# A change to a kernel

A Trainium2 kernel in raw Bass. Each change is traced through the code before it is run; then its result is given, and at the end why.

## The inputs

From the reference program:

~~~python
D_MODEL = 1024
BATCH = 1
SEQ = 512
DEPTH = 1
CHUNK = 64
PLE_DIM = 256
POOL_WIDTH = D_MODEL // 4
POOL_GROUPS = 4
POOL_GROUP_DIM = POOL_WIDTH // POOL_GROUPS
POOL_WINDOWS = (2, 4, 8, 16)
ATTN_HEAD_DIM = 64
ATTN_HEADS = (3 * D_MODEL // 8) // ATTN_HEAD_DIM
ATTN_WIDTH = ATTN_HEADS * ATTN_HEAD_DIM
N_PREV_CHUNKS = 8
BAND_CHUNKS = N_PREV_CHUNKS + 1
REL_CLIP = 128
SSM_WIDTH = D_MODEL - POOL_WIDTH - ATTN_WIDTH
SSM_GROUP_DIM = 16
SSM_GROUPS = SSM_WIDTH // SSM_GROUP_DIM
SSM_STATE = 64
MIX_WIDTH = POOL_WIDTH + ATTN_WIDTH + SSM_WIDTH
IN_PROJ_WIDTH = POOL_WIDTH + 3 * ATTN_WIDTH + SSM_WIDTH
N_EXPERTS = 16
N_EXPERT_GROUPS = 4
EXPERTS_PER_GROUP = N_EXPERTS // N_EXPERT_GROUPS
TOP_K = 2
D_EXPERT = D_MODEL // 4
DN_ALPHA = (2 * DEPTH) ** 0.25
DN_BETA = (8 * DEPTH) ** -0.25
NORM_EPS = 1e-5
kernel_name = 'hybrid_pool_chunkattn_s5_grouped_moe'
~~~

The reference program's inputs, by name, type and shape:

~~~text
x: float32 [1, 512, 1024]
p: float32 [1, 1, 512, 256]
w_in: float32 [1, 1024, 1792]
w_out: float32 [1, 1024, 1024]
w_pool: float32 [1, 4, 64, 64]
pool_scale: float32 [1, 256]
rel_bias: float32 [1, 6, 257]
ssm_a_re: float32 [1, 24, 64]
ssm_a_im: float32 [1, 24, 64]
ssm_log_dt: float32 [1, 24]
ssm_b_re: float32 [1, 24, 64, 16]
ssm_b_im: float32 [1, 24, 64, 16]
ssm_c_re: float32 [1, 24, 16, 64]
ssm_c_im: float32 [1, 24, 16, 64]
ssm_d: float32 [1, 384]
w_glu: float32 [1, 384, 384]
b_glu: float32 [1, 384]
g_pool: float32 [1, 256]
g_attn: float32 [1, 384]
g_ssm: float32 [1, 384]
ln1_g: float32 [1, 1024]
ln1_b: float32 [1, 1024]
ln2_g: float32 [1, 1024]
ln2_b: float32 [1, 1024]
w_router: float32 [1024, 16]
router_bias: float32 [16]
w_exp_gate: float32 [1, 16, 1024, 256]
w_exp_up: float32 [1, 16, 1024, 256]
w_exp_down: float32 [1, 16, 256, 1024]
w_ple_gate: float32 [1, 1024, 1024]
w_ple_proj: float32 [1, 256, 1024]
~~~

## The kernel

This version passes the check below. Parts that the changes do not touch are left out, as marked.

~~~python
from contextlib import ExitStack
import numpy as np
import concourse.bass as bass
from concourse import mybir
F32 = mybir.dt.float32
F32R = mybir.dt.float32r
I32 = mybir.dt.int32
ALU = mybir.AluOpType
ACT = mybir.ActivationFunctionType
AX = mybir.AxisListType
P = 128
D = 1024
T = 512
NT = T // P
KD = D // P
POOL_W, ATT_W, SSM_W = 256, 384, 384
IN_W = POOL_W + 3 * ATT_W + SSM_W
HEADS, HD = 6, 64
# ... lines 19 to 41 left out
NG = Q + G
C_ARE, C_AIM, C_LDT = 0, NG, 2 * NG
C_BRE = 3 * NG
C_BIM = C_BRE + NG * GD
C_CA = C_BIM + NG * GD
C_CB = C_CA + G * GD
SSM_COLS = C_CB + G * GD
V_D, V_BG, V_GAIN, V_PS, V_RB, V_RC = 0, 3, 6, 14, 16, 32
VEC_COLS = 38
FIRST_K = (0, 1, 2, 4, 6, KD)
QK_ORDER = (("q", 0), ("q", 1), ("q", 2), ("k", 0), ("k", 1), ("k", 2))
QK_BANKS = (3, 4, 5, 6, 1, 2)
POOL_BANKS = (7, 0)
# ... lines 55 to 61 stand in the diff
GLU_BANKS = (1, 2, 4)
PROB_AT = {0: 0, 2: 128, 3: 512, 1: 1024}
SCORE_AT = ({0: (1, 0), 2: (1, 128), 3: (2, 0), 1: (3, 0)},
            {0: (4, 0), 2: (4, 128), 3: (5, 0), 1: (3, 256)})
WO_SPLIT = (5, 6, 7, 0, 1)
MIX_AT = ((0, 1), (5, 6, 7), (2, 3, 4))
WO_AT = ((2, 1, 6), (7, 0, 3))
PG_AT, PP_AT = (2, 7), (1, 0)
PG_FIRST, PG_ORDER = (0, 1, 2), (5, 6, 7, 4, 3)
B_ROUTER, B_COUNT = 6, 3
B_TOK, B_GU, B_ACT, B_DN = (4, 5), (3, 6), (7, 0), (1, 2)
OH_BANKS = ((3, 6), (7, 0), (1, 2), (4, 5))
PT_AT = {0: 0, 1: 512, 3: 896, 2: 1024}
PT_BANKS = (0, 6, 3)
PT_UNITS = [((0,), 0, 512), ((1, 3), 512, 512), ((2,), 1024, 256)]
def trunk(nc, io, out):
    with ExitStack() as ctx:
# ... lines 79 to 83 left out
        RA = sb("region_a", [P, 14336])
# ... lines 85 to 87 left out
        RF = sb("region_f", [P, 4096])
        RG = sb("region_g", [P, 4096])
# ... lines 90 to 98 left out
        ln_mv = sb("ln_mv", [P, NT, 2])
        ln_rs = sb("ln_rs", [P, NT, 2])
        att_mx = sb("att_mx", [P, HEADS, NT])
        att_sm = sb("att_sm", [P, HEADS, NT])
# ... lines 103 to 105 left out
        w_ssm = RA[:, O_SSM:O_SSM + KD * 384].rearrange("p (k n) -> p k n", k=KD)
        w_q = RA[:, O_Q:O_Q + KD * 384].rearrange("p (k n) -> p k n", k=KD)
        w_k = RA[:, O_K:O_K + KD * 384].rearrange("p (k n) -> p k n", k=KD)
        w_v = RA[:, O_V:O_V + KD * 384].rearrange("p (k n) -> p k n", k=KD)
        w_up = RA[:, O_PL:O_PL + KD * 256].rearrange("p (k n) -> p k n", k=KD)
        prob = RA[:, 0:7680].rearrange("p (r n) -> p r n", r=HEADS)
        w_glu = RA[:, 12288:13440].rearrange("p (k n) -> p k n", k=3)
# ... lines 113 to 135 left out
        rbias = RF[:, 0:1536].rearrange("p (h n) -> p h n", h=HEADS)
        rot = RF[:, 1536:3096].rearrange("p (r q c) -> p r q c", r=2, q=Q)
        decay = RF[:, 3096:3864]
        xh = RF[:, :].rearrange("p (t d) -> p t d", t=NT)
# ... lines 140 to 142 left out
        probT = [home.rearrange("p (r n) -> p r n", r=2) for home in (RG[:, 0:2560], RA[:, 0:2560], RA[:, 2560:5120])]
# ... lines 144 to 164 left out
        sq2 = RA[:, 9216:10240].rearrange("p (r n) -> p r n", r=2)
        ebuf = [RA[:, 0:6144], RB[:, 0:6144], RA[:, 6144:12288], RC[:, 0:6144]]
# ... lines 167 to 173 left out
        pg_hi = over("ple_gate_upper", KD * D, A0 + 4 * 6144)
        pg_lo = over("ple_gate_lower", KD * D, C0)
        H_AT = (A0 + 4 * 4096, R0, R0 + 4 * 2048, B0 + 4 * 6144)
        h_hi = [over(f"hidden_upper{t}", D, H_AT[t]) for t in range(NT)]
        h_lo = [over(f"hidden_lower{t}", D, H_AT[t] + 4 * D) for t in range(NT)]
        gu_lo = [over(f"gate_up_lower{b}", 2 * KD * DE, E0[b]) for b in range(4)]
        wg_hi = over("glu_upper", 3 * SSM_W, A0 + 4 * 7680)
        wg_lo = over("glu_lower", 3 * SSM_W, A0 + 4 * 12288)
# ... lines 182 to 184 left out
        dn_lo = [over(f"down_lower{b}", 2 * D, E0[b] + 4 * 4096) for b in range(4)]
# ... lines 186 to 190 left out
        wo_hi = {k: over(f"out_upper{k}", D, at) for k, at in
                 ((0, A0), (1, A0 + 4 * D), (5, A0 + 4 * 2 * D), (6, A0 + 4 * 3 * D), (7, H0 + 4 * 6144))}
        wo_lo = {k: over(f"out_lower{k}", D, B0 + 4 * D * k) for k in WO_SPLIT}
# ... lines 194 to 204 left out
        bank = [ctx.enter_context(nc.psum_tensor(f"bank{i}", [P, 512], F32)) for i in range(8)]
# ... lines 206 to 209 left out
        h_d = dram("h_scratch", (T, D))
        inv_d = dram("slot_scratch", (SLOT_TILES * P, 2), I32)
        zero_d = dram("zero_scratch", (P, D))
        ye_d = dram("expert_scratch", (2 * T, D))
# ... lines 214 to 231 left out
        y_one = RA[:, 6144:8192].rearrange("p (t d) -> p t d", t=2)
        t_iota = RH[:, 7168:7168 + T]
        onehot = [over(f"onehot{i}", T, C0 + 4 * (8192 + i * T)) for i in range(LATE)]
        yl_hi = [over(f"late_upper{i}", D, B0 + 4 * (2 * i * D)) for i in range(LATE)]
        yl_lo = [over(f"late_lower{i}", D, B0 + 4 * ((2 * i + 1) * D)) for i in range(LATE)]
# ... lines 237 to 239 left out
        io_o = sb("io_o", [P, OVER])
        wgt = sb("wgt", [P, 2, NT])
        S = {n: sem(n) for n in (
            "xw_hi_set xw_lo_set x_in4 wq_in wo_hi_set wo_lo_set pe_mix wpg0_in x_in0 x_in1 x_in2 x_in3 wqk_in wv_in wup_in small_in par_in rb_in gp_in wglu_in rc_in "
            "wo_in wpg_in wpp_in ln_in xh_in "
            "const_set dve_step act_step gp_step uT_done qk_done pool_in_done v_done rates_in bx_ready bxT_done "
            "kern_in kern_done rot_ready xrot_done "
            "u_out u_back m0_in s_ready s_moved y_evac y_out y_back yin_ready gelu_done glu_lo_set glu_sig ssm_done "
            "pool_ready pool_mixed pe_u pe_qk pe_pool pe_v pe_bxT pe_kern pe_x pe_s pe_pt pe_pv pe_pm pe_y "
            "pe_glu s_read s_max p_exp p_norm pt_evac pv_evac sq_done sq_added pe_sq rms_sqrt x_scaled wo_read pe_wo "
            "ang trig rt_by_token sel_ready gu_hi_set gu_lo_set z_ready ln_sqrt h_ready pe_hT hT_evac h_out0 h_out1 h_out2 h_out3 pe_rt sig_rt pe_cnt slots_ready inv_put "
            "inv_back tok_ready ye_zero ple_hi_set ple_lo_set pe_pg pe_pp ple_sig ple_done "
            "e_in0 e_in1 e_in2 e_in3 hg_in0 hg_in1 hg_in2 hg_in3 ye_out0 ye_out1 ye_out2 ye_out3 pe_hgT hgT_evac pe_gu silu_done a_ready "
            "pe_aT aT_evac pe_dn ye_evac yh_set yl_set y2_in "
            "o_vec o_in o_hg o_act o_pe o_out o_round aT_hi dn_hi_set dn_lo_set "
            "y_in0 y_in1 y_in2 y_in3 o_acc z2_ready one_added var2_done o_dve out_st").split()}
        block = ctx.enter_context(nc.Block())
        w_in_v = io["w_in"].rearrange("(p k) n -> p k n", k=KD)
        eg_v = io["w_exp_gate"].rearrange("e (p k) n -> e p (k n)", k=KD)
        eu_v = io["w_exp_up"].rearrange("e (p k) n -> e p (k n)", k=KD)
        ed_v = io["w_exp_down"].rearrange("e (p k) n -> e p (k n)", k=2)
        @block.sync
        def _(sp):
            def load(dst, src, signal):
                sp.dma_start(dst, src).then_inc(S[signal], 16)
            xv = io["xT"].rearrange("(p k) t -> p k t", k=KD)
            for i in range(5):
                ks = slice(FIRST_K[i], FIRST_K[i + 1])
                load(xT[:, ks, :], xv[:, ks, :], f"x_in{i}")
                load(w_ssm[:, ks, :], w_in_v[:, ks, POOL_W + 3 * ATT_W:IN_W], f"x_in{i}")
            load(w_q, w_in_v[:, :, POOL_W:POOL_W + ATT_W], "wq_in")
            load(par[:, C_BRE:SSM_COLS], io["ssm_par"][:, C_BRE:SSM_COLS], "par_in")
# ... lines 272 to 274 left out
            load(w_v, w_in_v[:, :, POOL_W + 2 * ATT_W:POOL_W + 3 * ATT_W], "wv_in")
            sp.wait_ge(S["rot_ready"], 2)
            sp.dma_start(zero_d, RH[:, 3072:3072 + D]).then_inc(S["ye_zero"], 16)
# ... lines 278 to 291 left out
            load(w_glu, io["w_glu"].rearrange("(k p) n -> p k n", p=P), "wglu_in")
# ... lines 293 to 301 left out
            sp.wait_ge(S["s_read"], HEADS)
            load(xh, io["x"].rearrange("(t p) d -> p t d", p=P), "xh_in")
# ... lines 304 to 322 left out
            for t in range(NT):
                sp.wait_ge(S["h_ready"], t + 1)
                sp.dma_start(h_d[t * P:(t + 1) * P, :], xh[:, t, :]).then_inc(S[f"h_out{t}"], 16)
# ... lines 326 to 354 left out
            sp.wait_ge(S["y_in0"], 32)
# ... lines 356 to 370 left out
            for t in range(NT - 1):
                sp.wait_ge(S["o_dve"], t + 1)
                sp.dma_start(out[t * P:(t + 1) * P, :], xh[:, t, :]).then_inc(S["out_st"], 16)
            for half in range(2):
                cols = slice(half * 512, half * 512 + 512)
                sp.wait_ge(S["o_dve"], NT + half)
                sp.dma_start(out[(NT - 1) * P:NT * P, cols], xh[:, NT - 1, cols]).then_inc(S["out_st"], 16)
            sp.wait_ge(S["out_st"], 16 * (NT + 1))
        @block.gpsimd
        def _(gp):
            n = [0]
            def link(ins):
                n[0] += 1
                ins.then_inc(S["gp_step"], 1)
                gp.wait_ge(S["gp_step"], n[0])
# ... lines 386 to 413 left out
            while m < NC:
# ... lines 415 to 428 left out
                link(g.tensor_tensor(orr, orr, t, ALU.subtract))
# ... lines 430 to 443 left out
            gp.wait_ge(S["pool_in_done"], 2)
# ... lines 445 to 459 left out
            g.tensor_tensor(a, a, plT, ALU.subtract).then_inc(S["pool_ready"], 1)
# ... lines 461 to 464 left out
            def scale_x(t):
                g.tensor_scalar(xh[:, t, :], xh[:, t, :], ALPHA, None, ALU.mult).then_inc(S["x_scaled"], 1)
# ... lines 467 to 485 left out
            def gather(dst, idx, signal):
                gp.indirect_dma_start(out=dst, out_offset=None, in_=h_d,
                                      in_offset=bass.IndirectOffsetOnAxis(ap=idx, axis=0),
                                      bounds_check=T - 1, oob_is_err=False).then_inc(S[signal], 16)
            def scatter(idx, src, signal):
                gp.indirect_dma_start(out=ye_d, out_offset=bass.IndirectOffsetOnAxis(ap=idx, axis=0),
                                      in_=src, in_offset=None,
                                      bounds_check=2 * T - 1, oob_is_err=False).then_inc(S[signal], 16)
# ... lines 494 to 512 left out
            gp.wait_ge(S["y_in0"], 32)
            for t in range(2, NT):
                gp.dma_start(xh[:, t, :], yv[t, 0], accum_op=ALU.add).then_inc(S[f"y_in{t}"], 16)
            with gp.If(n_over > 0):
# ... lines 517 to 519 left out
                gp.wait_ge(S["one_added"], 1)
                for c in range(2 * NT):
                    gp.dma_start(ye_d[c * P:(c + 1) * P, :], zero_d).then_inc(S["o_acc"], 16)
                gp.wait_ge(S["o_acc"], 16 * 2 * NT)
# ... lines 524 to 533 left out
                for k in range(2):
                    for t in range(NT):
                        gp.dma_start(xh[:, t, :], yv[t, k], accum_op=ALU.add).then_inc(S["o_acc"], 16)
                    gp.wait_ge(S["o_acc"], 16 * NT * (3 + k))
        @block.scalar
        def _(ac):
            a = nc.scalar
            n = [0]
            def link(ins):
                n[0] += 1
                ins.then_inc(S["act_step"], 1)
                ac.wait_ge(S["act_step"], n[0])
# ... lines 546 to 556 left out
            for i in range(3):
                ac.wait_ge(S[f"x_in{2 + i}"], 32)
                k = slice(2 + 2 * i, 4 + 2 * i)
                a.activation(ux_hi[:, 2 * i * T:2 * (i + 1) * T].rearrange("p (k t) -> p k t", k=2), xT[:, k, :], ACT.Copy).then_inc(S["xw_hi_set"], 1)
                a.activation(uw_hi[:, 2 * i * SSM_W:2 * (i + 1) * SSM_W].rearrange("p (k n) -> p k n", k=2), w_ssm[:, k, :],
                             ACT.Copy).then_inc(S["xw_hi_set"], 1)
            ac.wait_ge(S["wq_in"], 16)
            a.activation(qw_hi[:].rearrange("p (k n) -> p k n", k=6), w_q[:, 2:KD, :], ACT.Copy).then_inc(S["xw_hi_set"], 1)
            ac.wait_ge(S["small_in"], 32)
            for m in range(2):
                link(a.activation(ps_gain[:, m:m + 1], vec[:, V_PS + m:V_PS + m + 1], ACT.Copy, scale=gain(m)))
            ac.wait_ge(S["par_in"], 16)
            link(a.activation(par[64:P, C_CA:C_CB], par[64:P, C_CA:C_CB], ACT.Copy, scale=-1.0))
            link(a.activation(par[:, C_CB:SSM_COLS], par[:, C_CB:SSM_COLS], ACT.Copy, scale=-1.0))
            a.activation(cp[:, :, 0, :], par[:, C_CA:C_CB].rearrange("p (g h) -> p g h", g=G), ACT.Copy).then_inc(S["kern_in"], 1)
            for m in range(3):
                ac.wait_ge(S["pe_u"], m + 1)
                a.activation(uT[:, m, :].rearrange("p (j c) -> p j c", j=CH),
                             bank[m][:].rearrange("p (c j) -> p j c", j=CH), ACT.Copy).then_inc(S["uT_done"], 1)
# ... lines 576 to 578 left out
            def qk_copy(n):
                name, m = QK_ORDER[n]
                ac.wait_ge(S["pe_qk"], n + 1)
                a.activation((qT if name == "q" else kT)[:, m, :], bank[QK_BANKS[n]][:], ACT.Copy).then_inc(S["qk_done"], 1)
            def pool_copy(m):
                ac.wait_ge(S["pe_pool"], m + 1)
                a.activation(plT[:, m, :], bank[POOL_BANKS[m]][:], ACT.Copy).then_inc(S["pool_in_done"], 1)
            ac.wait_ge(S["wqk_in"], 16)
            a.activation(kw_hi[:].rearrange("p (k n) -> p k n", k=6), w_k[:, 2:KD, 0:P], ACT.Copy).then_inc(S["xw_hi_set"], 1)
# ... lines 588 to 594 left out
            a.activation(b_st[0:64], bb[0:64, 0, Q:NG, :], ACT.Copy).then_inc(S["kern_in"], 1)
            a.activation(b_st[64:P], bb[64:P, 1, Q:NG, :], ACT.Copy).then_inc(S["kern_in"], 1)
            qk_copy(3)
            for k in range(6):
                ac.wait_ge(S["pe_bxT"], k + 1)
                r, q = k // 3, 4 * (k % 3)
                a.activation(bxT[:, r, q:q + 4, :], bank[BXT_BANKS[k]][:].rearrange("p (q s) -> p q s", q=4),
                             ACT.Copy).then_inc(S["bxT_done"], 1)
            def exps(h):
                ac.wait_ge(S["s_max"], h + 1)
                for i in range(NT):
                    o, w = PROB_AT[i], (i + 1) * P
                    blk = prob[:, h, o:o + w]
                    last = a.activation(blk, blk, ACT.Exp, bias=att_mx[:, h, i:i + 1],
                                        accum_out=att_sm[:, h, i:i + 1])
                    if i < NT - 1:
                        link(last)
                last.then_inc(S["p_exp"], 1)
            pool_copy(0)
            for m, w in ((0, 4), (1, 2)):
                ac.wait_ge(S["pe_kern"], m + 1)
                a.activation(kern[:, 4 * m:4 * m + w], bank[KERN_BANKS[m]][:, 0:w * P].rearrange("p (n l h) -> p n l h", n=w, l=CH),
                             ACT.Copy).then_inc(S["kern_done"], 1)
            exps(0)
            exps(1)
# ... lines 620 to 625 stand in the diff
            def pt_copy(h):
                for u, (_, o, w) in enumerate(PT_UNITS):
                    k = 3 * h + u
                    ac.wait_ge(S["pe_pt"], k + 1)
                    a.activation(probT[h // 2][:, h % 2, o:o + w], bank[PT_BANKS[k % 3]][:, 0:w], ACT.Copy).then_inc(S["pt_evac"], 1)
            def pv_copy(pair, dst):
                ac.wait_ge(S["pe_pv"], pair + 1)
                a.activation(hdT[:, 2 + pair, :], bank[PV_BANKS[pair]][:], ACT.Copy, scale=gain(2 + pair)).then_inc(S["pv_evac"], 1)
                a.activation(dst, bank[PV_BANKS[pair]][:], ACT.Square).then_inc(S["sq_done"], 1)
            def gate(m):
                ac.wait_ge(S["pe_glu"], m + 1)
                a.activation(sgl[:, m, :], bank[GLU_BANKS[m]][:], ACT.Sigmoid, bias=vec[:, V_BG + m:V_BG + m + 1]).then_inc(S["glu_sig"], 1)
            def ssm_square(m, dst):
                ac.wait_ge(S["ssm_done"], 2 * m + 1)
                a.activation(dst, sgl[:, m, :], ACT.Square).then_inc(S["sq_done"], 1)
            def y_copy(m):
# ... lines 642 to 671 stand in the diff
            gate(0)
            gate(1)
            ac.wait_ge(S["pool_ready"], 1)
            ssm_square(0, ssum[1])
            gate(2)
            ssm_square(1, sq2[:, 0, :])
            for m in range(2):
                ac.wait_ge(S["pe_pm"], m + 1)
                a.activation(hdT[:, m, :], bank[PM_BANKS[m]][:], ACT.Copy, scale=ps_gain[:, m:m + 1]).then_inc(S["pool_mixed"], 1)
            ssm_square(2, sq2[:, 1, :])
            a.activation(ssum[0], bank[PM_BANKS[0]][:], ACT.Square, scale=vec[:, V_PS:V_PS + 1]).then_inc(S["sq_done"], 1)
            ac.wait_ge(S["sq_added"], 1)
            a.activation(sq2[:, 0, :], bank[PM_BANKS[1]][:], ACT.Square, scale=vec[:, V_PS + 1:V_PS + 2]).then_inc(S["sq_done"], 1)
# ... lines 685 to 691 left out
            for k in WO_SPLIT:
                a.activation(hd_hi[k][:], hdT[:, k, P:T], ACT.Copy).then_inc(S["wo_hi_set"], 1)
            ac.wait_ge(S["wo_in"], 16)
            for k in (0, 1, 5, 6, 7):
                a.activation(wo_hi[k][:], w_o[:, k, :], ACT.Copy).then_inc(S["wo_hi_set"], 1)
            def gate_upper(k):
                a.activation(pg_hi[:, k * D:(k + 1) * D], w_pg[:, k, :], ACT.Copy).then_inc(S["ple_hi_set"], 1)
# ... lines 699 to 702 left out
            for g in range(3):
                a.activation(rms_r[:, g, :], bank[4][:, g * NT:(g + 1) * NT], ACT.Sqrt, bias=eps_t[:],
# ... lines 705 to 707 left out
            def hT_copy(t):
                for u in range(2):
                    ac.wait_ge(S["pe_hT"], 2 * t + u + 1)
                    a.activation(hT[:, 4 * u:4 * u + 4, t * P:(t + 1) * P], bank[4 + u][:].rearrange("p (k t) -> p k t", k=4),
                                 ACT.Copy).then_inc(S["hT_evac"], 1)
            def hidden_upper(t):
                ac.wait_ge(S["hT_evac"], 2 * t + 2)
                a.activation(h_hi[t][:].rearrange("p (k t) -> p k t", k=KD), hT[:, :, t * P:(t + 1) * P], ACT.Copy).then_inc(S["ple_hi_set"], 1)
# ... lines 716 to 722 left out
            for t in range(NT):
                ac.wait_ge(S["z_ready"], t + 1)
                a.activation(ln_rs[:, t, 0:1], ln_mv[:, t, 1:2], ACT.Sqrt, bias=eps_t[:]).then_inc(S["ln_sqrt"], 1)
# ... lines 726 to 736 left out
            a.activation(rtT, bank[B_ROUTER][:], ACT.Copy).then_inc(S["sig_rt"], 1)
# ... lines 738 to 741 left out
            def hgT_copy(e, r):
                ac.wait_ge(S["pe_hgT"], e + 1)
                a.activation(hgT[:, r, 0:2, :], bank[B_TOK[0]][:, 0:2 * P].rearrange("p (k s) -> p k s", k=2), ACT.Copy)
                a.activation(x_hi[r][:, 0:2 * P], bank[B_TOK[0]][:, 2 * P:4 * P], ACT.Copy).then_inc(S["hgT_evac"], 1)
                a.activation(x_hi[r][:, 2 * P:6 * P], bank[B_TOK[1]][:], ACT.Copy).then_inc(S["hgT_evac"], 1)
            def gate_up_upper(b, loads):
                ac.wait_ge(S[f"e_in{b}"], 48 * loads)
                for c in range(KS // 2):
                    at = (KD - KS + 2 * c) * DE
                    a.activation(gu_hi[:].rearrange("p (u n) -> p u n", u=2)[:, :, 2 * c * DE:2 * (c + 1) * DE],
                                 ebuf[b][:, 0:4096].rearrange("p (u n) -> p u n", u=2)[:, :, at:at + 2 * DE], ACT.Copy).then_inc(S["gu_hi_set"], 1)
            def expert(e, b, loads, last=False):
                r = b % 2
                if last:
                    ac.wait_ge(S[f"e_in{b}"], 48 * loads)
                    ac.wait_ge(S["pe_dn"], NE - 3)
                    a.activation(dn_hi_last[:], ebuf[b][:, 4096:6144], ACT.Copy).then_inc(S["dn_hi_set"], 1)
# ... lines 759 to 764 left out
                a.activation(act_hi[r][:], bank[B_ACT[r]][:, 0:DE], ACT.Copy).then_inc(S["aT_hi"], 1)
# ... lines 766 to 768 left out
                a.activation(dn_hi[:], ebuf[b][:, 4096:6144], ACT.Copy).then_inc(S["dn_hi_set"], 1)
            def y_copy(e, halves):
# ... lines 771 to 774 left out
                for half in halves:
                    a.activation(y_e[b][:, half * 512:half * 512 + 512], bank[B_DN[half]][:], ACT.Copy,
                                 scale=inv_w[:, e, 1:2]).then_inc(S["ye_evac"], 1)
            def late_upper(i, half, banks):
                a.activation(yl_hi[i][:, half * 512:half * 512 + 512], bank[banks[half]][:], ACT.Copy,
# ... lines 780 to 793 left out
                ac.wait_ge(S["pe_dn"], NE + half)
                late_upper(1, half, B_TOK)
            n_over = ac.value_load(over_i[0:1, 0:1], min_val=0, max_val=OVER)
            with ac.If(n_over > 0):
                with ac.Fori(0, OVER) as o:
                    with ac.If(o < n_over):
                        ac.wait_ge(S["o_pe"], 4 * o + 1)
                        for u in range(2):
                            a.activation(hgT[:, 0, 4 * u:4 * u + 4, :], bank[B_TOK[u]][:].rearrange("p (k s) -> p k s", k=4),
                                         ACT.Copy).then_inc(S["o_act"], 1)
                        ac.wait_ge(S["o_pe"], 4 * o + 2)
                        a.activation(act_e[:, 0, 0, :], bank[B_GU[0]][:, 0:DE], ACT.Silu).then_inc(S["o_act"], 1)
                        ac.wait_ge(S["o_pe"], 4 * o + 3)
                        a.activation(act_e[:, 0, 2, :], bank[B_ACT[0]][:, 0:DE], ACT.Copy).then_inc(S["o_act"], 1)
            def deviation(t):
                ac.wait_ge(S["z2_ready"], t + 1)
                a.activation(RA[:, (8 + t) * D:(9 + t) * D], xh[:, t, :], ACT.Square, bias=ln_mv[:, t, 0:1],
                             accum_out=ln_mv[:, t, 1:2]).then_inc(S["var2_done"], 1)
                ac.wait_ge(S["var2_done"], t + 1)
                a.activation(ln_rs[:, t, 0:1], ln_mv[:, t, 1:2], ACT.Sqrt, bias=eps_t[:], scale=1.0 / D).then_inc(S["ln_sqrt"], 1)
            a.preload_act_table(ACT.Sqrt)
            for t in range(NT):
                deviation(t)
        @block.tensor
        def _(pe):
            mm = nc.tensor.matmul
            def project(bank_i, w, m, signal):
                for k in range(KD):
                    last = mm(bank[bank_i][:], w[:, k, m * P:(m + 1) * P], xT[:, k, :], start=(k == 0), stop=(k == KD - 1))
                last.then_inc(S[signal], 1)
            pe.wait_ge(S["gp_step"], 2)
            for _ in range(7):
                mm(bank[7][:, 0:P], ones[:], ones[:], start=True, stop=True)
            for k in range(2):
                pe.wait_ge(S[f"x_in{k}"], 32)
# ... lines 829 to 847 left out
            def qk_split(n, w, w_hi, w_lo, width, parts):
                _, m = QK_ORDER[n]
# ... lines 850 to 860 left out
            def v_tile(t, bank_i):
                for k in range(KD):
                    last = mm(bank[bank_i][:, 0:ATT_W], xT[:, k, t * P:(t + 1) * P], w_v[:, k, :], start=(k == 0), stop=(k == KD - 1))
                last.then_inc(S["pe_v"], 1)
# ... lines 865 to 884 left out
            def products(pair):
                for r in range(2):
                    for q in range(Q):
                        if q % 6 == 0:
                            for signal, count in pair[2 * r + q // 6]:
                                pe.wait_ge(S[signal], count)
                        for h in range(2):
                            last = mm(bank[X_BANKS[r][q // 6]][64 * h:64 * h + 64, (q % 6) * NC:(q % 6 + 1) * NC], bxT[:, r, q, 64 * h:64 * h + 64],
                                      uch[:, 2 * q + h, :], start=True, stop=True)
                last.then_inc(S["pe_x"], 1)
            def turn_probs(h):
                pe.wait_ge(S["p_norm"], h + 1)
                for u, (tiles, _, _) in enumerate(PT_UNITS):
                    k = 3 * h + u
                    if k >= 3:
                        pe.wait_ge(S["pt_evac"], k - 2)
                    else:
                        signal, count = (("y_evac", 2), ("y_evac", 3), ("s_read", HEADS))[k]
                        pe.wait_ge(S[signal], count)
                    c = 0
                    for j in tiles:
                        for i in range(j, NT):
                            o = PROB_AT[i] + j * P
                            last = nc.tensor.transpose(bank[PT_BANKS[k % 3]][:, c:c + P], prob[:, h, o:o + P], ident[:])
                            c += P
                    last.then_inc(S["pe_pt"], 1)
            def weigh_values(pair):
                for j in range(NT):
                    o = PT_AT[j]
                    for odd in range(2):
                        h = 2 * pair + odd
                        last = mm(bank[PV_BANKS[pair]][64 * odd:64 * odd + 64, j * P:T], vN[:, j, h * HD:(h + 1) * HD],
                                  probT[pair][:, odd, o:o + T - j * P], start=(j == 0), stop=(j == NT - 1))
# ... lines 918 to 928 left out
            for n, (signal, count) in enumerate([("uT_done", 3), ("uT_done", 3), ("qk_done", 4), ("bxT_done", 1), ("bxT_done", 2), ("bxT_done", 3)]):
                pe.wait_ge(S[signal], count)
# ... lines 931 to 935 left out
            pe.wait_ge(S["s_read"], 2)
            for n in range(G // 4):
                for i in range(4):
                    g, at = 4 * n + i, 32 * i
                    last = mm(bank[KERN_BANKS[n // 4]][at:at + GD, (n % 4) * P:(n % 4 + 1) * P], b_st[:, g, :],
                              cp[:, g, 0:CH, :].rearrange("p l h -> p (l h)"), start=True, stop=True, tile_position=(0, at))
                if n in (3, 5):
                    last.then_inc(S["pe_kern"], 1)
            pe.wait_ge(S["u_back"], 16)
            products([[("s_read", 2)], [("pool_in_done", 1)], [("bxT_done", 5)], [("bxT_done", 6)]])
            pe.wait_ge(S["kern_done"], 1)
            qk(4)
            pe.wait_ge(S["kern_done"], 2)
            qk(5)
            pe.wait_ge(S["xrot_done"], 1)
# ... lines 951 to 960 stand in the diff
                    dst = bank[Y_BANKS[m]][:, i * NC:(i + 1) * NC]
                    mm(dst, m0[:, g].rearrange("p l h -> p (l h)"), uch[:, g, :], start=True, stop=False)
                    last = mm(dst, cp[:, g, 1:CH + 1, :].rearrange("p l h -> p (l h)"), s_in[:, g, :], start=False, stop=True)
# ... lines 964 to 973 stand in the diff
            v_tile(2, V_BANKS[2])
            turn_probs(2)
            turn_probs(3)
            v_tile(3, V_BANKS[3])
            turn_probs(4)
            turn_probs(5)
            def glu(m, bank_i):
                for k in range(3):
                    w = slice(k * SSM_W + m * P, k * SSM_W + (m + 1) * P)
                    x = slice(k * T, (k + 1) * T)
                    mm(bank[bank_i][:], wg_hi[:, w], gelu_hi[:, x], start=(k == 0), stop=False)
                    mm(bank[bank_i][:], wg_hi[:, w], gelu_lo[:, x], start=False, stop=False)
                    last = mm(bank[bank_i][:], wg_lo[:, w], gelu_hi[:, x], start=False, stop=(k == 2))
                last.then_inc(S["pe_glu"], 1)
            def mix_part(t, half, group, then=None):
                for i, k in enumerate(MIX_AT[group]):
# ... lines 990 to 993 left out
                return last
            def mix_split(t, half, group):
                ks = MIX_AT[group]
                terms = [(x[k], w[k]) for x, w in ((hd_hi, wo_hi), (hd_lo, wo_hi), (hd_hi, wo_lo)) for k in ks]
                for i, (x, w) in enumerate(terms):
                    mm(bank[WO_AT[half][group]][:], x[:, (t - 1) * P:t * P], w[:, half * 512:half * 512 + 512],
                       start=(i == 0), stop=(i == len(terms) - 1))
            def sum_squares(group, t):
                return mm(bank[4][:, group * NT + t:group * NT + t + 1], ssum[group][:, t * P:(t + 1) * P], ones[:, 0:1], start=True, stop=True)
            pe.wait_ge(S["glu_lo_set"], 4)
            pe.wait_ge(S["v_done"], 3)
            for m in range(3):
                glu(m, GLU_BANKS[m])
            pe.wait_ge(S["pool_ready"], 1)
            pe.wait_ge(S["gp_in"], 64)
            pe.wait_ge(S["pt_evac"], 3 * HEADS)
            for m in range(2):
                mm(bank[PM_BANKS[m]][:], w_pl[:, m, :], pl_s[:, 0, m, :], start=True, stop=True).then_inc(S["pe_pm"], 1)
            pe.wait_ge(S["v_done"], 4)
            for pair in range(3):
                weigh_values(pair)
            pe.wait_ge(S["wo_in"], 16)
            pe.wait_ge(S["pool_mixed"], 2)
            pe.wait_ge(S["glu_sig"], 3)
            pe.wait_ge(S["sq_added"], 3)
            mix_part(0, 0, 0, lambda i: sum_squares(0, i))
            mix_part(0, 1, 0, lambda i: sum_squares(0, 2 + i)).then_inc(S["pe_mix"], 1)
            pe.wait_ge(S["ssm_done"], 6)
            mix_part(0, 0, 1, lambda i: sum_squares(1, i))
            mix_part(0, 1, 1, lambda i: sum_squares(1, 3) if i == 0 else None).then_inc(S["pe_mix"], 1)
            pe.wait_ge(S["pv_evac"], 3)
# ... lines 1025 to 1037 left out
            def turn_h(t):
                pe.wait_ge(S["h_ready"], t + 1)
                for u in range(2):
# ... lines 1041 to 1044 left out
                    for i in range(4):
                        last = nc.tensor.transpose(bank[4 + u][:, i * P:(i + 1) * P], xh[:, t, 4 * u + i:D:KD], ident[:])
                    last.then_inc(S["pe_hT"], 1)
            def ple_gate(k):
# ... lines 1049 to 1055 left out
                for c in range(KD):
                    w = slice(c * D + half * 512, c * D + half * 512 + 512)
# ... lines 1058 to 1105 left out
            def turn_tokens(r):
                for k in range(KD):
                    last = nc.tensor.transpose(bank[B_TOK[k // 4]][:, (k % 4) * P:(k % 4 + 1) * P], hg[:, r, k:D:KD], ident[:])
# ... lines 1109 to 1139 left out
            def down_split(b, r, w_hi=dn_hi, banks=B_DN, signal=None):
                w_lo = dn_lo[b]
                for half in range(2):
                    terms = [(k, x, w) for x, w in ((act_hi, w_hi), (act_hi, w_lo), (act_lo, w_hi)) for k in range(2)]
                    for i, (k, x, w) in enumerate(terms):
                        if signal is not None and half == 0 and i == 4:
                            pe.wait_ge(S["aT_evac"], NE)
                        last = mm(bank[banks[half]][:], x[r][:, k * P:(k + 1) * P], w[:, k * D + half * 512:k * D + half * 512 + 512],
                                  start=(i == 0), stop=(i == len(terms) - 1))
                    if signal is not None:
                        last.then_inc(S[signal], 1)
# ... lines 1151 to 1208 left out
            def to_tokens(t, half, i, start, stop):
                for n_, y in enumerate((yl_hi[i], yl_lo[i])):
# ... lines 1211 to 1246 left out
        def _(dv):
# ... lines 1248 to 1250 left out
            def link(ins):
                n[0] += 1
                ins.then_inc(S["dve_step"], 1)
                dv.wait_ge(S["dve_step"], n[0])
            def cmul(o_r, o_i, a_r, a_i, b_r, b_i, t):
                link(tt(t, a_i, b_i, ALU.mult))
                link(tt(o_r, a_r, b_r, ALU.mult))
                link(tt(o_r, o_r, t, ALU.subtract))
# ... lines 1259 to 1281 left out
            def u_lower(i):
                k = slice(2 + 2 * i, 4 + 2 * i)
                dv.wait_ge(S["xw_hi_set"], 2 * i + 1)
                tt(ux_lo[:, 2 * i * T:2 * (i + 1) * T].rearrange("p (k t) -> p k t", k=2), xT[:, k, :],
                   ux_hi[:, 2 * i * T:2 * (i + 1) * T].rearrange("p (k t) -> p k t", k=2), ALU.subtract).then_inc(S["xw_lo_set"], 1)
                dv.wait_ge(S["xw_hi_set"], 2 * i + 2)
                tt(uw_lo[:, 2 * i * SSM_W:2 * (i + 1) * SSM_W].rearrange("p (k n) -> p k n", k=2), w_ssm[:, k, :],
                   uw_hi[:, 2 * i * SSM_W:2 * (i + 1) * SSM_W].rearrange("p (k n) -> p k n", k=2), ALU.subtract).then_inc(S["xw_lo_set"], 1)
# ... lines 1290 to 1307 left out
            link(tt(c3, c3, nr, ALU.subtract))
# ... lines 1309 to 1318 left out
            tt(qw_lo[:].rearrange("p (k n) -> p k n", k=6), w_q[:, 2:KD, :], qw_hi[:].rearrange("p (k n) -> p k n", k=6),
               ALU.subtract).then_inc(S["xw_lo_set"], 1)
# ... lines 1321 to 1328 left out
            tt(kw_lo[:].rearrange("p (k n) -> p k n", k=6)[:, :, 0:P], w_k[:, 2:KD, 0:P], kw_hi[:].rearrange("p (k n) -> p k n", k=6),
               ALU.subtract).then_inc(S["xw_lo_set"], 1)
# ... lines 1331 to 1346 left out
            def add_bias(h):
# ... lines 1348 to 1353 left out
                for i in range(NT):
                    (b, c), o = SCORE_AT[h % 2][i], PROB_AT[i]
                    old = max(i - 1, 0) * P
                    near = (i + 1) * P - old
                    if old:
                        ts(prob[:, r, o:o + old], bank[b][:, c:c + old], HD ** -0.5,
                           vec[:, V_RC + h:V_RC + h + 1], ALU.mult, ALU.add)
                    last = stt(prob[:, r, o + old:o + old + near], bank[b][:, c + old:c + old + near], HD ** -0.5,
                               rbias[:, h, 256 - near:256], ALU.mult, ALU.add)
                last.then_inc(S["s_read"], 1)
            def row_max(h):
                dv.wait_ge(S["s_read"], h + 1)
# ... lines 1366 to 1370 left out
            def normalise(h):
                dv.wait_ge(S["p_exp"], h + 1)
                r = h
                link(v.reciprocal(att_sm[:, r, :], att_sm[:, r, :]))
                for i in range(NT):
                    o, w = PROB_AT[i], (i + 1) * P
                    last = ts(prob[:, r, o:o + w], prob[:, r, o:o + w], att_sm[:, r, i:i + 1], None, ALU.mult)
                last.then_inc(S["p_norm"], 1)
# ... lines 1379 to 1400 left out
            last.then_inc(S["xrot_done"], 1)
            dv.wait_ge(S["xrot_done"], 1)
            link(tt(x_rot[:, 0, :], x_rot[:, 0, :], x_tmp[:, 0, :], ALU.add))
            link(tt(x_rot[:, 1, :], x_rot[:, 1, :], x_tmp[:, 1, :], ALU.subtract))
# ... lines 1405 to 1411 left out
            link(v.memset(s_i[:, :, 0:1], 0.0))
            link(tt(s_r[:, :, c1_], r_r[:, :, c0], cosv[:, :, c0], ALU.mult))
            link(tt(tq[:, :, c1_], r_i[:, :, c0], sinv[:, :, c0], ALU.mult))
            link(tt(s_r[:, :, c1_], s_r[:, :, c1_], tq[:, :, c1_], ALU.subtract))
            link(tt(s_i[:, :, c1_], r_i[:, :, c0], cosv[:, :, c0], ALU.mult))
            link(tt(tq[:, :, c1_], r_r[:, :, c0], sinv[:, :, c0], ALU.mult))
            tt(s_i[:, :, c1_], s_i[:, :, c1_], tq[:, :, c1_], ALU.add).then_inc(S["s_ready"], 1)
            normalise(0)
            normalise(1)
            add_bias(2)
            add_bias(3)
            row_max(2)
# ... lines 1424 to 1440 stand in the diff
            for m in range(3):
                dv.wait_ge(S["glu_sig"], m + 1)
                tt(sgl[:, m, :], geluT[:, m, :], sgl[:, m, :], ALU.mult).then_inc(S["ssm_done"], 1)
                dv.wait_ge(S["ssm_done"], 2 * m + 1)
                ts(hdT[:, 5 + m, :], sgl[:, m, :], vec[:, V_GAIN + 5 + m:V_GAIN + 6 + m], None, ALU.mult).then_inc(S["ssm_done"], 1)
            def gate_lower(k):
                tt(pg_lo[:, k * D:(k + 1) * D], w_pg[:, k, :], pg_hi[:, k * D:(k + 1) * D], ALU.subtract).then_inc(S["ple_lo_set"], 1)
            def gate_lower_of(i):
                dv.wait_ge(S["ple_hi_set"], i + 1)
                gate_lower(PG_ORDER[i])
            def out_lower(k, i):
                dv.wait_ge(S["wo_hi_set"], i)
                tt(wo_lo[k][:], w_o[:, k, :], wo_hi[k][:], ALU.subtract).then_inc(S["wo_lo_set"], 1)
            dv.wait_ge(S["wpg0_in"], 16)
            dv.wait_ge(S["pe_glu"], 3)
            for k in PG_FIRST:
                link(v.tensor_copy(pg_hi[:, k * D:(k + 1) * D], w_pg[:, k, :]))
                gate_lower(k)
            for i, k in enumerate(WO_SPLIT):
                dv.wait_ge(S["wo_hi_set"], i + 1)
                tt(hd_lo[k][:], hdT[:, k, P:T], hd_hi[k][:], ALU.subtract).then_inc(S["wo_lo_set"], 1)
# ... lines 1462 to 1472 left out
            def normalise_rows(t, signal, sqrt_signal, count):
                link(v.reciprocal(ln_rs[:, t, 1:2], ln_rs[:, t, 0:1]))
                link(ts(xh[:, t, :], xh[:, t, :], ln_mv[:, t, 0:1], ln_rs[:, t, 1:2], ALU.subtract, ALU.mult))
                link(tt(xh[:, t, :], xh[:, t, :], lng, ALU.mult))
                tt(xh[:, t, :], xh[:, t, :], lnb, ALU.add).then_inc(S[signal], 1)
            def hidden_lower(t):
                dv.wait_ge(S["ple_hi_set"], len(PG_ORDER) + t + 1)
                tt(h_lo[t][:].rearrange("p (k t) -> p k t", k=KD), hT[:, :, t * P:(t + 1) * P],
                   h_hi[t][:].rearrange("p (k t) -> p k t", k=KD), ALU.subtract).then_inc(S["ple_lo_set"], 1)
            for t in range(NT):
                dv.wait_ge(S["x_scaled"], t + 1)
                for half_ in range(2):
                    dv.wait_ge(S["pe_wo"], 2 * t + half_ + 1)
                    cols = slice(half_ * 512, half_ * 512 + 512)
                    for group in range(3):
                        last = stt(xh[:, t, cols], bank[WO_AT[half_][group]][:], rms_r[:, group, t:t + 1], xh[:, t, cols], ALU.mult, ALU.add)
# ... lines 1489 to 1492 left out
                    link(v.bn_stats(ln_st[:, t, 6 * half_:6 * half_ + 6], xh[:, t, cols]))
                v.bn_aggr(ln_mv[:, t, :], ln_st[:, t, :]).then_inc(S["z_ready"], 1)
# ... lines 1495 to 1505 left out
            def ple_sum(k):
# ... lines 1507 to 1514 left out
                stt(xh[:, t, cols], xh[:, t, cols], ALPHA, ple_t[:, cols], ALU.mult, ALU.add).then_inc(S["ple_done"], 1)
# ... lines 1516 to 1580 left out
            link(tt(base, cum, more, ALU.subtract))
# ... lines 1582 to 1584 left out
            link(tt(cnt, e_off[:], base, ALU.subtract))
# ... lines 1586 to 1617 left out
            def gate_up_lower(e, b):
                dv.wait_ge(S["hgT_evac"], 2 * e + 2)
                r = b % 2
                tt(x_lo[:, 0:2 * P], bank[B_TOK[0]][:, 2 * P:4 * P], x_hi[r][:, 0:2 * P], ALU.subtract)
                tt(x_lo[:, 2 * P:6 * P], bank[B_TOK[1]][:], x_hi[r][:, 2 * P:6 * P], ALU.subtract).then_inc(S["gu_lo_set"], 1)
# ... lines 1623 to 1625 left out
                for c in range(KS // 2):
                    dv.wait_ge(S["gu_hi_set"], KS // 2 * e + c + 1)
                    at = (KD - KS + 2 * c) * DE
                    tt(w_lo[:, :, at:at + 2 * DE], w[:, :, at:at + 2 * DE], w_hi[:, :, 2 * c * DE:2 * (c + 1) * DE], ALU.subtract).then_inc(S["gu_lo_set"], 1)
            def lower_parts(e, b):
                dv.wait_ge(S["aT_hi"], e + 1)
                tt(act_lo[b % 2][:], bank[B_ACT[b % 2]][:, 0:DE], act_hi[b % 2][:], ALU.subtract).then_inc(S["aT_evac"], 1)
                dv.wait_ge(S["dn_hi_set"], e + 1)
                tt(dn_lo[b][:], ebuf[b][:, 4096:6144], dn_hi[:], ALU.subtract).then_inc(S["dn_lo_set"], 1)
            def step(e, b, last=False):
# ... lines 1636 to 1639 left out
                else:
                    dv.wait_ge(S["dn_hi_set"], NE)
                    tt(dn_lo[b][:], ebuf[b][:, 4096:6144], dn_hi_last[:], ALU.subtract).then_inc(S["dn_lo_set"], 1)
                    dv.wait_ge(S["aT_hi"], NE)
                    tt(act_lo[b % 2][:], bank[B_ACT[b % 2]][:, 0:DE], act_hi[b % 2][:], ALU.subtract).then_inc(S["aT_evac"], 1)
# ... lines 1645 to 1651 left out
            def late_lower(i, half, banks):
                dv.wait_ge(S["yh_set"], 2 * i + half + 1)
                cols = slice(half * 512, half * 512 + 512)
                stt(yl_lo[i][:, cols], bank[banks[half]][:], inv_w[:, NE - LATE + i, 1:2], yl_hi[i][:, cols],
                    ALU.mult, ALU.subtract).then_inc(S["yl_set"], 1)
# ... lines 1657 to 1661 left out
            for i, banks in enumerate((B_DN, B_TOK)):
# ... lines 1663 to 1665 left out
            dv.wait_ge(S["y_in0"], 32)
            tt(xh[:, 0, :], xh[:, 0, :], y_one[:, 0, :], ALU.add).then_inc(S["one_added"], 1)
            dv.wait_ge(S["one_added"], 1)
            n_over = dv.value_load(over_i[0:1, 0:1], min_val=0, max_val=OVER)
            dv.wait_ge(S["ye_out0"], 16 * NE // 4)
            with dv.If(n_over > 0):
# ... lines 1672 to 1683 left out
                dv.wait_ge(S["o_acc"], 16 * NT * 4)
            dv.wait_ge(S["ln_in"], 64)
            def combine(t):
# ... lines 1687 to 1689 left out
                for half in range(2):
                    cols = slice(half * 512, half * 512 + 512)
                    link(stt(xh[:, t, cols], bank[OH_BANKS[t][half]][:], 1.0, xh[:, t, cols], ALU.mult, ALU.add,
                             accum_out=ln_st[:, t, half:half + 1]))
                ts(ln_mv[:, t, 0:1], ln_st[:, t, 0:1], ln_st[:, t, 1:2], -1.0 / D, ALU.add, ALU.mult).then_inc(S["z2_ready"], 1)
            def centred(t):
                return RE[:, t * D:(t + 1) * D]
            def centre(t):
                dv.wait_ge(S["z2_ready"], t + 1)
                link(stt(centred(t), xh[:, t, :], ln_mv[:, t, 0:1], lng2, ALU.add, ALU.mult))
            def scale(t):
                dv.wait_ge(S["ln_sqrt"], NT + t + 1)
                link(v.reciprocal(ln_rs[:, t, 1:2], ln_rs[:, t, 0:1]))
                for cols in ((slice(0, D),) if t < NT - 1 else (slice(0, 512), slice(512, D))):
                    stt(xh[:, t, cols], centred(t)[:, cols], ln_rs[:, t, 1:2], lnb2[:, cols], ALU.mult, ALU.add).then_inc(S["o_dve"], 1)
# ... lines 1705 to 1716 left out
def _lay_out(inputs):
# ... lines 1718 to 1742 left out
    return {
        "xT": a["x"][0].T, "x": a["x"][0], "pT": a["p"][0, 0].T, "w_in": a["w_in"][0][:, projected], "w_out": a["w_out"][0][mixed],
        "w_pool": a["w_pool"][0], "rel_tab": tab.transpose(1, 0, 2), "ssm_par": par, "vec": vec, "rcnt": rcnt,
        "w_glu": a["w_glu"][0][order][:, order], "w_router": a["w_router"],
# ... lines 1747 to 1750 left out
def kernel(**inputs):
# ... lines 1752 to 1756 left out
    out = nc.dram_tensor("out", (T, D), F32, kind="ExternalOutput").ap()
    trunk(nc, io, out)
    r = run_bass_kernel_spmd(nc, [{"in_" + k: v for k, v in arrays.items()}], core_ids=[0])
    return r.results[0]["out"].reshape(1, T, D)
~~~

## The check

Each version is built for the chip and then run in the instruction-level simulator with its race detector on. The run must end, and the outputs must be finite and agree with the reference within bounds. A version can fail by a data race, a semaphore race, a deadlock, NaN or inf, wrong values, a read of memory that it has not written, or a refusal by the build. The simulator fills memory that was never written with NaN and refuses most reads of bytes that still belong to an earlier tile.

## Change 1, to the kernel above

~~~diff
--- before.py
+++ after.py
@@ -55,7 +55,7 @@
 BXT_BANKS = (7, 0, 6, 7, 0, 6)
 KERN_BANKS = (1, 2)
 X_BANKS = ((3, 7), (0, 6))
-V_BANKS = (7, 1, 2, 5)
+V_BANKS = (6, 7, 2, 5)
 PM_BANKS = (7, 0)
 Y_BANKS = (7, 0, 6)
 PV_BANKS = (5, 6, 3)
@@ -620,6 +620,8 @@
             qk_copy(4)
             qk_copy(5)
             pool_copy(1)
+            ac.wait_ge(S["wglu_in"], 16)
+            a.activation(wg_hi[:], w_glu.rearrange("p k n -> p (k n)"), ACT.Copy).then_inc(S["gelu_done"], 1)
             def v_copy(t):
                 ac.wait_ge(S["pe_v"], t + 1)
                 a.activation(vN[:, t, :], bank[V_BANKS[t]][:, 0:ATT_W], ACT.Copy).then_inc(S["v_done"], 1)
@@ -642,30 +644,26 @@
                 ac.wait_ge(S["pe_y"], m + 1)
                 a.activation(y_ch[:, 8 * m:8 * m + 8, :], bank[Y_BANKS[m]][:].rearrange("p (g c) -> p g c", g=8),
                              ACT.Copy).then_inc(S["y_evac"], 1)
+            v_copy(0)
             exps(2)
             exps(3)
             ac.wait_ge(S["s_moved"], 64)
             for m in range(3):
                 y_copy(m)
-            exps(4)
-            v_copy(0)
-            exps(5)
             v_copy(1)
             pt_copy(0)
             pt_copy(1)
+            exps(4)
+            exps(5)
             for m in range(3):
                 ac.wait_ge(S["yin_ready"], m + 1)
                 a.activation(geluT[:, m, :].rearrange("p (c j) -> p c j", j=CH),
                              yT[:, m, :].rearrange("p (j c) -> p c j", j=CH), ACT.Gelu_apprx_tanh).then_inc(S["act_step"], 1)
-            v_copy(2)
-            pt_copy(2)
-            pt_copy(3)
             n[0] += 3
             ac.wait_ge(S["act_step"], n[0])
-            ac.wait_ge(S["wglu_in"], 16)
-            a.activation(wg_hi[:], w_glu.rearrange("p k n -> p (k n)"), ACT.Copy).then_inc(S["gelu_done"], 1)
             for m in range(3):
                 a.activation(gelu_hi[:, m * T:(m + 1) * T], geluT[:, m, :], ACT.Copy).then_inc(S["gelu_done"], 1)
+            v_copy(2)
             v_copy(3)
             pt_copy(4)
             pt_copy(5)
@@ -951,10 +949,12 @@
             project(POOL_BANKS[1], w_up, 1, "pe_pool")
             pe.wait_ge(S["qk_done"], 6)
             scores(1)
+            pe.wait_ge(S["wv_in"], 16)
+            v_tile(0, V_BANKS[0])
             pe.wait_ge(S["s_moved"], 64)
             pe.wait_ge(S["m0_in"], 16 * CH * 2)
             pe.wait_ge(S["gp_in"], 16 * (4 + CH * 2))
-            for m, (signal, count) in enumerate([("xrot_done", 1), ("pool_in_done", 2), ("xrot_done", 1)]):
+            for m, (signal, count) in enumerate([("xrot_done", 1), ("pool_in_done", 2), ("v_done", 1)]):
                 pe.wait_ge(S[signal], count)
                 for i in range(8):
                     g = 8 * m + i
@@ -964,10 +964,7 @@
                 last.then_inc(S["pe_y"], 1)
             pe.wait_ge(S["s_read"], 4)
             scores(2)
-            pe.wait_ge(S["wv_in"], 16)
             pe.wait_ge(S["y_evac"], 1)
-            v_tile(0, V_BANKS[0])
-            pe.wait_ge(S["s_read"], 5)
             v_tile(1, V_BANKS[1])
             turn_probs(0)
             turn_probs(1)
@@ -1424,17 +1421,22 @@
             row_max(3)
             normalise(2)
             normalise(3)
+            dv.wait_ge(S["gelu_done"], 1)
+            tt(wg_lo[:], w_glu.rearrange("p k n -> p (k n)"), wg_hi[:], ALU.subtract).then_inc(S["glu_lo_set"], 1)
             add_bias(4)
             add_bias(5)
             row_max(4)
             row_max(5)
-            normalise(4)
             dv.wait_ge(S["y_back"], 48)
             for m in range(3):
                 stt(yT[:, m, :], uT[:, m, :], vec[:, V_D + m:V_D + m + 1], yT[:, m, :], ALU.mult, ALU.add).then_inc(S["yin_ready"], 1)
+            normalise(4)
             normalise(5)
-            dv.wait_ge(S["gelu_done"], 1)
-            tt(wg_lo[:], w_glu.rearrange("p k n -> p (k n)"), wg_hi[:], ALU.subtract).then_inc(S["glu_lo_set"], 1)
+            for h in (2, 3):
+                for u, (_, o, w) in enumerate(PT_UNITS):
+                    k = 3 * h + u
+                    dv.wait_ge(S["pe_pt"], k + 1)
+                    v.tensor_copy(probT[h // 2][:, h % 2, o:o + w], bank[PT_BANKS[k % 3]][:, 0:w]).then_inc(S["pt_evac"], 1)
             for m in range(3):
                 dv.wait_ge(S["gelu_done"], m + 2)
                 tt(gelu_lo[:, m * T:(m + 1) * T], geluT[:, m, :], gelu_hi[:, m * T:(m + 1) * T], ALU.subtract).then_inc(S["glu_lo_set"], 1)
~~~

### Trace

1. Hunks in order.
 - `V_BANKS` goes from (7,1,2,5) to (6,7,2,5).
 - ACT: `wg_hi` and its `wglu_in` wait move up behind `pool_copy(1)`.
 - ACT: `v_copy(0)` moves before `exps(2)`; `exps(4)` and `exps(5)` move behind `pt_copy(1)`; `pt_copy(2)` and `pt_copy(3)` go; `v_copy(2)` moves behind the gelu copies.
 - PE: `v_tile(0)` moves behind `scores(1)`; the third Y tile waits `v_done` 1; the `s_read` 5 wait goes.
 - DVE: `wg_lo` moves up, `normalise(4)` moves behind yT, and six `v.tensor_copy` evacuations (k = 6..11) are added, incrementing `pt_evac`.

2. Is bank 6 free for the early `v_tile(0)`? Its last users were `X_BANKS[1]` products. `pe.wait_ge(S["xrot_done"], 1)` stands ahead, the same wait that used to admit the Y tile to bank 6. `scores(1)` uses banks 1 to 5 only. The next writer, Y tile m=2, waits `v_done` 1, after `v_copy(0)`. Bank 7 for `v_tile(1)` follows `y_evac` 1, and `Y_BANKS[0]` is 7. That closes both.

3. The `s_read` 5 wait protected bank 1, which no V tile uses now. `v_tile(2)` writes bank 2, and `turn_probs(0)` has waited `("s_read", HEADS)` by k=2. Bank 5 is covered by the same wait.

4. Are the bytes of `wg_hi` free early? It starts at RA column 7680, just past `prob`, and holds 1152 elements. `qk_copy(5)` and `pool_copy(1)` precede it on ACT, so the q, k and pool projections are finished. `w_v` is still live, but the O_ offsets are left out. So is the home of `vN`, written earlier by `v_copy(0)`. Nothing printed shows a conflict.

5. Deadlock? ACT waits `wglu_in` before `exps(2)`; SP's preceding waits are left out. DVE's `gelu_done` 1 comes from that ACT copy. `v_copy(0)` needs `pe_v` 1, issued before the Y tiles. `pt_copy(0)` needs `y_evac` 2 and 3, then `s_read` 6; DVE reaches `add_bias(5)` without `exps(4)`. `normalise(4)` needs `p_exp` 5, after `pt_copy(1)`. No printed cycle.

6. Are the DVE copies legal? PSUM fp32 to SBUF is allowed on VectorE. `probT[1]` is RA 0:2560, over prob heads 0 and 1; `pe_pt` 7 lies behind all their transposes. Good.

7. `pt_evac` now has two incrementing engines. PE waits `k - 2` before transpose unit k. At the first handover, k=7 wants 5, meaning ACT copies 0..4. Could DVE copy 6 supply it? DVE first passes `normalise(5)`, waiting `p_exp` 6; ACT produces that after `pt_copy(1)` in its strict FIFO. Copies 0..5 are thus done before DVE copy 6. Closed.

8. Middle trips: k=9 waits 7 and k=11 waits 9, with increments from DVE copies only, in order. k=12 waits 10; copies 0..11 are the only candidates and they are in order, so 10 means copies 0..9.

9. Second handover: PE issues k=12 into bank 0 and raises `pe_pt` to 13. ACT's `pt_copy(4)` starts with copy 12, waiting only `pe_pt` 13. DVE copies 10 and 11 may be unfinished at count 10. PE k=13 waits 11: the increment may be DVE copy 10 or ACT copy 12. If it is copy 12, PE writes `PT_BANKS[1]` = 6 while DVE copy 10 still reads bank 6. Likewise k=14 waits 12, for bank 3 and copy 11.

10. Does another edge put ACT copy 12 behind DVE copy 10? ACT's preceding `v_copy(3)` waits `pe_v` 4. `v_tile(3)` follows k=11, which waited only 9, so it covers copy 8. The gelu copies wait `yin_ready`, earlier still on DVE. `pe_pt` 13 carries copies up to 9. DVE and ACT have independent streams; the Trainium skill's architecture page says they synchronise only through semaphores. The suspicion stands.

11. The final `pt_evac` 18 needs every copy, so `weigh_values` is fine in itself.

12. Ranking: the unordered increments of `pt_evac` at the k=13 wait come first; the bank 6 overlap follows only if copy 12 wins. Timing normally favours copy 10, so values could come out right, but the wait can be met by different increments. The forecast is a semaphore race.

Verdict before the run: it fails with a semaphore race (chance of passing: 10 in 100).

### Result

The version failed with a semaphore race.

~~~text
SemaphoreRace: Activation (I-965) increments semaphore 173:pt_evac from 12 to 13 and is not ordered after PE (I-1934)'s wait for it >= 11, which can be met by DVE (I-3712) (incremented it to 11) and also by this update: on hardware the wait may pass after either.
~~~

## Trying a fix

Step 9 found this race: PE's `pt_evac` wait for 11 can be met by DVE copy 10 or by ACT copy 12, whose increment the message shows as 12 to 13. ACT must wait for all twelve earlier copies before `pt_copy(4)`, covering k=14 too.

~~~diff
--- before.py
+++ after.py
@@ -666,4 +666,5 @@
             v_copy(2)
             v_copy(3)
+            ac.wait_ge(S["pt_evac"], 12)
             pt_copy(4)
             pt_copy(5)
~~~

Only copies 0 to 11 can supply the count of 12, so ACT's later increments are ordered after everything that PE's waits for 11 and 12 count. Their transposes and `exps(5)` precede the new wait, and no printed wait makes DVE's copies depend on `pt_copy(4)`, so no deadlock is expected. The remaining risk is a fault in left-out lines or in the moved `wg_hi`, which the first stop may have hidden. Chance of passing: 85 in 100.

The patched version passed the check.

The run confirms that the added ACT wait removes the reported race and deadlocks nothing in the simulator; the patched version was not run on a chip, and no hunk was tested alone. The patch cures the fault. ACT can no longer start copy 12 while DVE copies 10 or 11 run. "ACT must wait" is too strong: raising PE's `pt_evac` wait before k=12 from 10 to 12 would also serve.

## Why change 1 failed

An increment that a wait for at least a count did not count is safe when it is ordered after that wait, or after the increments that the wait counted. The message states the case where neither holds. Before the change ACT alone raised `pt_evac`, in strict FIFO order, so any count named its copies.

A chip could be harmed: PE may write bank 6 while DVE still reads it for copy 10. The Trainium skill's PSUM page calls that a bank collision, with wrong data. Not run.

The trace in hindsight. The forecast was right. Steps 8 to 10 decided it.

Step 7's closing of the first handover agrees with the pass: the patched version leaves DVE's copies on `pt_evac` there and adds no wait. The pass settles, for the simulator, the left-out points of steps 4 and 5: the home of `vN`, the `O_` offsets and SP's order before `wglu_in`. The bank 6 and bank 3 overlaps that step 9 named cannot occur in the patched version, because ACT's copy 12 follows DVE's copies 10 and 11.

To carry over. When part of a series of copies moves to another engine but keeps one counting semaphore, check at both handovers whether the new engine's next increment can stand in for the old engine's unfinished one.
